# A change to a kernel

A Trainium2 kernel in Tile. Each change is traced through the code before it is run; then its result is given, and at the end why.

## The inputs

From the reference program:

~~~python
D_MODEL = 1024
BATCH = 1
SEQ = 1024
DEPTH = 2
N_MIXERS = 2
N_GLA = (DEPTH + 1) // 2
N_DIFF = DEPTH // 2
GLA_HEADS = 4
GLA_DK = D_MODEL // 2
GLA_DV = D_MODEL
GLA_HK = GLA_DK // GLA_HEADS
GLA_HV = GLA_DV // GLA_HEADS
GLA_GATE_RANK = 16
GLA_TAU = 16.0
GLA_CHUNK = 64
DIFF_HEADS = 8
DIFF_HEAD_DIM = D_MODEL // (2 * DIFF_HEADS)
Q_BLOCK = 128
D_FF = -(-8 * D_MODEL // (3 * 256)) * 256
NORM_EPS = 1e-6
SUBLN_EPS = 1e-5
kernel_name = "hybrid_gla_diffattn_swiglu"
_drawn_inputs = setup_inputs
def setup_inputs(seed: int = 0) -> dict:
    key = jax.random.key(seed)
    ks = jax.random.split(key, 20)
    D = D_MODEL
    def w(k, shape, fan_in):
        return jax.random.normal(k, shape, jnp.float32) * fan_in ** -0.5
    def gain(k, shape):
        return 1.0 + 0.02 * jax.random.normal(k, shape, jnp.float32)
    gla_in_w = 2 * GLA_DK + 2 * GLA_DV
    return {
        "x": jax.random.normal(ks[0], (BATCH, SEQ, D), jnp.float32),
        "gla_w_in": w(ks[1], (N_GLA, D, gla_in_w), D),
        "gla_w_gate_a": w(ks[2], (N_GLA, D, GLA_GATE_RANK), D),
        "gla_w_gate_b": w(ks[3], (N_GLA, GLA_GATE_RANK, GLA_DK), GLA_GATE_RANK),
        "gla_b_gate": 0.1 * jax.random.normal(ks[4], (N_GLA, GLA_DK), jnp.float32),
        "gla_norm": gain(ks[5], (N_GLA, GLA_HV)),
        "gla_w_out": w(ks[6], (N_GLA, GLA_DV, D), GLA_DV),
        "diff_w_in": w(ks[7], (N_DIFF, D, 3 * D), D),
        "diff_lam_q1": 0.1 * jax.random.normal(ks[8], (N_DIFF, DIFF_HEAD_DIM), jnp.float32),
        "diff_lam_k1": 0.1 * jax.random.normal(ks[9], (N_DIFF, DIFF_HEAD_DIM), jnp.float32),
        "diff_lam_q2": 0.1 * jax.random.normal(ks[10], (N_DIFF, DIFF_HEAD_DIM), jnp.float32),
        "diff_lam_k2": 0.1 * jax.random.normal(ks[11], (N_DIFF, DIFF_HEAD_DIM), jnp.float32),
        "diff_norm": gain(ks[12], (N_DIFF, 2 * DIFF_HEAD_DIM)),
        "diff_w_out": w(ks[13], (N_DIFF, D, D), D),
        "norm_mixer": gain(ks[14], (DEPTH, D)),
        "norm_ffn": gain(ks[15], (DEPTH, D)),
        "ffn_w_in": w(ks[16], (DEPTH, D, 2 * D_FF), D),
        "ffn_w_out": w(ks[17], (DEPTH, D_FF, D), D_FF),
        "norm_final": gain(ks[18], (D,)),
    }
def setup_inputs(seed=0):
    import zlib
    import numpy as np
    out = dict(_drawn_inputs(seed))
    spreads = {}
    factors = {'gla_norm': 3.797,
     'diff_lam_k1': 8.0,
     'diff_lam_q2': 8.0,
     'diff_norm': 6.419,
     'norm_ffn': 2.761,
     'norm_final': 2.902}
    for name, (base, spread) in spreads.items():
        noise = np.random.default_rng([zlib.crc32(name.encode()), seed]).standard_normal(out[name].shape)
        drawn = base * np.exp(spread * noise) if base else spread * noise
        out[name] = __import__('jax').numpy.asarray(drawn.astype(out[name].dtype))
    for name, factor in factors.items():
        out[name] = (out[name] * factor).astype(out[name].dtype)
    return out
~~~

## The kernel

This version passes the check below. Parts that the changes do not touch are left out, as marked.

~~~python
import math
from contextlib import ExitStack
import concourse.bass as bass
import concourse.tile as tile
from concourse import mybir
from concourse._compat import with_exitstack
F32 = mybir.dt.float32
F32R = mybir.dt.float32r
BF16 = mybir.dt.bfloat16
U8 = mybir.dt.uint8
AF = mybir.ActivationFunctionType
ALU = mybir.AluOpType
AX = mybir.AxisListType
P = 128
S = 1024
D = 1024
KD = D // P
NH = 2
HT = S // NH
# ... lines 20 to 25 left out
NG = 5
# ... lines 27 to 29 left out
def merge(main, filler):
    if not main:
        return list(filler)
    out, done = [], 0
    n, k = len(main), len(filler)
    for i, f in enumerate(main):
        out.append(f)
        upto = (i + 1) * k // n
        out.extend(filler[done:upto])
        done = upto
    return out
def emit(steps):
    for f in steps:
        f()
@with_exitstack
def trunk_kernel(ctx: ExitStack, tc: tile.TileContext, xT, gin, gv, ga, gb, gout,
# ... lines 46 to 49 left out
    xpool = ctx.enter_context(tc.tile_pool(name="xpool", bufs=1))
    hpool = ctx.enter_context(tc.tile_pool(name="hpool", bufs=1))
    tmp = ctx.enter_context(tc.tile_pool(name="tmp", bufs=2))
# ... lines 53 to 62 left out
    xt = [[xpool.tile([P, HT], F32, name=f"x{k}_{s}") for s in range(NH)] for k in range(KD)]
    def load_x(s, ks=range(KD)):
        for k in ks:
            nc.sync.dma_start(out=xt[k][s], in_=xT[k * P:(k + 1) * P, s * HT:(s + 1) * HT])
# ... lines 67 to 78 left out
    def lam_consts():
        lamb = tmp.tile([P, HT], F32, name="sq", bufs=2)[:, :256].rearrange("p (a b) -> p a b", a=4)
        nc.scalar.dma_start(out=lamb, in_=lamv.partition_broadcast(P))
        pr = tmp.tile([P, HT], F32, name="sq", bufs=2)[:, :128].rearrange("p (a b) -> p a b", a=2)
        for i in range(2):
            nc.vector.tensor_tensor(out=pr[:, i, :], in0=lamb[:, 2 * i, :], in1=lamb[:, 2 * i + 1, :], op=ALU.mult)
        nc.vector.reduce_sum(out=dots, in_=pr, axis=AX.X)
        nc.scalar.activation(out=dots, in_=dots, func=AF.Exp)
        nc.vector.tensor_tensor(out=neglam, in0=dots[:, 1:2], in1=dots[:, 0:1], op=ALU.subtract)
        nc.vector.tensor_scalar(out=neglam, in0=neglam, scalar1=-LAMBDA_INIT, scalar2=None, op0=ALU.add)
        nc.vector.tensor_scalar(out=gdiff, in0=vec[:, 42:43], scalar1=1.0 - LAMBDA_INIT, scalar2=None,
                                op0=ALU.mult)
    wpool = ctx.enter_context(tc.tile_pool(name="wpool", bufs=1))
    dram = ctx.enter_context(tc.tile_pool(name="dram", bufs=1, space=bass.MemoryType.DRAM))
    PS = {}
    def psum(pc, *pools):
        for name, bufs in pools:
            PS[name] = pc.enter_context(tc.tile_pool(name=name, bufs=bufs, space=bass.MemoryType.PSUM,
                                                     reuse_waits="tile"))
    def bank(name="A"):
        return PS[name].tile([P, HT], F32, name=f"ps{name}")
    turn = {"i": 3}
    def raw_w():
        return wpool.tile([P, 1024], F32, name="wraw", bufs=2)
    def w_set(i):
        return [wpool.tile([P, 1024], F32R, name=f"w{i}{c}") for c in "hl"]
    def load_w(src, sub=nc.vector.tensor_tensor):
        raw = raw_w()
        hi, lo = w_set(turn["i"])
        turn["i"] = (turn["i"] + 1) % NW
        nc.sync.dma_start(out=raw, in_=src)
        nc.scalar.copy(out=hi, in_=raw)
        tmp_last["w"] = sub(out=lo, in0=raw, in1=hi.bitcast(F32), op=ALU.subtract).ins
        return hi, lo
    def split(hi, lo, src):
        ins = nc.scalar.copy(out=hi, in_=src)
        nc.vector.tensor_tensor(out=lo, in0=src, in1=hi.bitcast(F32), op=ALU.subtract)
        return ins
    def mm3(ps, ahi, alo, bhi, blo, start, stop):
        mm(ps, ahi, bhi, start=start, stop=False)
        mm(ps, ahi, blo, start=False, stop=False)
        mm(ps, alo, bhi, start=False, stop=stop)
    tmp_last = {}
    def exp_ln_table():
        return tc.keep_in_program_order(nc.scalar.preload_act_table_set("natural_log_exp_and_others"))
    def scratch(name):
        return tmp.tile([P, HT], F32, name=name, bufs=2 if name == "sq" else 1)
    def rstd_of(sqsum, n, eps, pool, rs=None, t=None, c=slice(0, HT), parts=False):
        ps = bank(pool)[:, c]
        sqsum = sqsum[:, c]
        if parts:
            hi = tmp.tile([P, HT], F32R, name="sq", bufs=2)[:, c]
            lo = tmp.tile([P, HT], F32R, name="rs", bufs=1)[:, c]
            nc.scalar.copy(out=hi, in_=sqsum)
            nc.vector.tensor_tensor(out=lo, in0=sqsum, in1=hi.bitcast(F32), op=ALU.subtract)
            mm(ps, onesr, hi, start=True, stop=False)
            mm(ps, onesr, lo, start=False, stop=True)
# ... lines 136 to 138 left out
        rstd_chain(ps, rs, (t or scratch("sq"))[:, c], n, eps)
        return rs
    def rstd_chain(ps, rs, t, n, eps):
        nc.scalar.activation(out=rs, in_=ps, func=AF.Ln, scale=1.0 / n, bias=eps6 if eps == 1e-6 else eps5)
        tmp_last["rs"] = nc.scalar.activation(out=rs, in_=rs, func=AF.Exp, scale=-0.5).ins
        nc.vector.scalar_tensor_tensor(out=t, in0=ps, scalar=n * eps, in1=rs, op0=ALU.add, op1=ALU.mult)
        nc.vector.scalar_tensor_tensor(out=t, in0=t, scalar=-0.5 / n, in1=rs, op0=ALU.mult, op1=ALU.mult)
        nc.vector.scalar_tensor_tensor(out=rs, in0=t, scalar=1.5, in1=rs, op0=ALU.add, op1=ALU.mult)
    def squares(s, ks, acc=None, c=slice(0, HT)):
        for k in ks:
            sq = scratch("sq") if acc else scratch("sqacc")
            nc.scalar.activation(out=sq[:, c], in_=xt[k][s][:, c], func=AF.Square)
            if acc:
                tmp_last["sq"] = nc.vector.tensor_tensor(out=acc[:, c], in0=acc[:, c], in1=sq[:, c], op=ALU.add).ins
            acc = acc or sq
        return acc
    def rms_stats(s, rs=None):
        return rstd_of(squares(s, range(KD)), D, 1e-6, "A", rs)
    hh = [[None] * NH for _ in range(KD)]
    hl = [[None] * NH for _ in range(KD)]
    def norm_h(gcol, s):
        rs = rms_stats(s)
        for k in range(KD):
            t = tmp.tile([P, HT], F32, name="sq", bufs=2)
            nc.vector.scalar_tensor_tensor(out=t, in0=xt[k][s], scalar=vec[:, gcol + k:gcol + k + 1],
                                           in1=rs, op0=ALU.mult, op1=ALU.mult)
            hh[k][s] = hpool.tile([P, HT], F32R, name=f"hh{k}_{s}")
            hl[k][s] = hpool.tile([P, HT], F32R, name=f"hl{k}_{s}")
            split(hh[k][s], hl[k][s], t)
    def h_of(s):
        return [hh[k][s] for k in range(KD)], [hl[k][s] for k in range(KD)]
    def proj_half(w, s, ps, ks=range(KD)):
        hi, lo = w
        for k in ks:
            mm3(ps, hi[:, k * P:(k + 1) * P], lo[:, k * P:(k + 1) * P], hh[k][s], hl[k][s],
                k == 0, k == KD - 1)
    def out_half(wts, acts, s, m, ps=None):
        ps = bank() if ps is None else ps
        n = len(wts)
        for i, ((hi, lo), (ah, al)) in enumerate(zip(wts, acts)):
            mm3(ps, hi[:, m * P:(m + 1) * P], lo[:, m * P:(m + 1) * P], ah, al, i == 0, i == n - 1)
        nc.vector.tensor_tensor(out=xt[m][s], in0=xt[m][s], in1=ps, op=ALU.add)
    def first_weights(layer, s):
        w = []
        for i in range(2):
            raw = raw_w()
            nc.sync.dma_start(out=raw, in_=fin[layer, i * DFT])
            blk = []
            for j in range(2):
                hi, lo = [hpool.tile([P, HT], F32R, name=f"h{c}{2 * i + j}_{s}") for c in "hl"]
                split(hi, lo, raw[:, j * HT:(j + 1) * HT])
                blk += [(hi[:, o:o + P], lo[:, o:o + P]) for o in range(0, HT, P)]
            w.append(blk)
        return {"g": w[0], "u": w[1]}
    pcA = ExitStack()
    psum(pcA, ("A", 3), ("B", 5))
    with ExitStack() as pc:
        gp = pc.enter_context(tc.tile_pool(name="gp", bufs=1))
        spare = {"s": None, "i": 0}
        def work():
# ... lines 199 to 203 left out
            return hpool.tile([P, HT], F32, name="u", tag=f"h{'hl'[i % 2]}{i // 2}_{spare['s']}")
# ... lines 205 to 210 left out
        def load_gate():
            hi, lo = load_w(ga)
            v = lambda t: t.rearrange("p (k c) -> p k c", c=P)[:, :, 16:32]
            nc.vector.tensor_copy(out=v(hi), in_=v(lo))
            return hi
        def gate1_steps(w, s, ps):
            def one(k):
                for h in (hh[k][s], hl[k][s]):
                    mm(ps, w[:, k * P:(k + 1) * P], h, start=k == 0 and h is hh[k][s],
                       stop=k == KD - 1 and h is hl[k][s])
            return [lambda k=k: one(k) for k in range(KD)]
        scale = {}
        def first_tokens(k):
            x, g = xt[k][0], vec[:, k:k + 1]
            hh[k][0], hl[k][0] = [hpool.tile([P, HT], F32R, name=f"h{c}{k}_0") for c in "hl"]
            nc.scalar.mul(hh[k][0], x, g)
            nc.vector.scalar_tensor_tensor(out=hl[k][0], in0=x, scalar=g, in1=hh[k][0].bitcast(F32), op0=ALU.mult,
                                           op1=ALU.subtract)
            scale["acc"] = squares(0, [k], scale.get("acc"))
        def first_scale():
            acc = scale["acc"]
            ps = bank("B")[:, :CPH]
            for t in range(CPH):
                mm(ps[:, t:t + 1], acc[:, t * P:(t + 1) * P], ones[:, :1], start=True, stop=True)
            scale["row"] = rstd_of(acc, D, 1e-6, "B", hpool.tile([P, HT], F32, name="hl7_1"))
            scale["col"], t = [gp.tile([P, CPH], F32, name=f"scale{i}") for i in range(2)]
            rstd_chain(ps, scale["col"], t, D, 1e-6)
        def scaled(out, ps, s, f=None):
# ... lines 239 to 244 left out
            elif f is None:
# ... lines 246 to 252 left out
        def gate1(s):
            ps = bank()
            emit(gate1_steps(load_gate(), s, ps))
# ... lines 256 to 282 left out
        def norm_late():
            with tc.issue_after(tl["done", GH - 2].ins):
                norm_h(0, 1)
        def norm_early():
            with tc.issue_after(tl["done", NU - 2].ins):
                norm_h(16, 0)
        def qkv_steps(u):
            s, h = divmod(u, GH)
            steps = []
            def qk(which, idx):
                w = load_w(gin[idx])
                ps = bank()
                proj_half(w, s, ps)
                qk_out(which, u, ps)
            def vstep(t, c):
                if t == 0:
                    c["w"] = [load_w(gv[h, i]) for i in range(2)]
                if t % 2 == 0:
                    c["ps"] = bank()
# ... lines 302 to 304 left out
                for k in range(KD):
                    hi, lo = c["w"][k // 4]
                    j = (k % 4) * 256
                    mm3(ps, hh[k][s][:, o:o + P], hl[k][s][:, o:o + P], hi[:, j:j + 256], lo[:, j:j + 256],
                        k == 0, k == KD - 1)
# ... lines 310 to 326 left out
        def r_steps(u):
            s, h = divmod(u, GH)
            def rstep(vt):
                w = load_w(gin[8 + 2 * h + vt])
                ps = bank()
# ... lines 332 to 336 left out
        def unit_steps(u):
# ... lines 338 to 341 left out
            def gate():
                zp = bank("B")
# ... lines 344 to 351 left out
                nc.vector.scalar_tensor_tensor(out=gk, in0=zp, scalar=0.0, in1=e, op0=ALU.min, op1=ALU.subtract)
                bp = bank("B")
# ... lines 354 to 358 left out
            def level(m):
# ... lines 360 to 369 left out
                ps = bank("B")
                nc.vector.tensor_tensor(out=L1, in0=bv[:, :, 1, :], in1=mid, op=ALU.subtract)
                if m > 1:
                    nc.vector.tensor_tensor(out=L0, in0=mid, in1=bv[:, :, 0, :], op=ALU.subtract)
# ... lines 374 to 382 left out
                for t in range(CPH):
                    ns = slice(t * nb, (t + 1) * nb)
# ... lines 385 to 396 left out
            def diag():
                q, k = tl["q", u], tl["k", u]
                ps = bank("B")
                for t in range(CPH):
                    sl = slice(t * P, (t + 1) * P)
                    mm(ps[:, sl], k[:, sl], q[:, sl], start=True, stop=True)
                nc.vector.copy_predicated(out=at, mask=masks[0], data=ps)
            def kdec():
# ... lines 405 to 408 left out
                nc.vector.tensor_tensor(out=kd.rearrange("p (c t) -> p c t", t=P),
                                        in0=b3[:, :, P - 1:P].broadcast_to([P, CPH, P]), in1=b3, op=ALU.subtract)
                nc.scalar.activation(out=kd, in_=kd, func=AF.Exp)
                nc.vector.tensor_tensor(out=kd, in0=kd, in1=k, op=ALU.mult)
                tp = bank("B")
# ... lines 414 to 424 left out
            def state():
                kdT, last = c["kdT"], c["last"]
                for t in range(c["n"]):
                    if t % 2 == 0:
                        kv = bank("B")
# ... lines 430 to 438 left out
                    else:
                        nc.vector.scalar_tensor_tensor(out=st, in0=tl["s", h, cc], scalar=last[:, t:t + 1],
                                                       in1=kvp, op0=ALU.mult, op1=ALU.add)
                    tl["s", h, cc + 1] = st
            def outp(vt):
                ps = bank("B")
                vs = slice(vt * P, (vt + 1) * P)
                for t in range(CPH):
                    cc = s * CPH + t
                    sl = slice(t * P, (t + 1) * P)
# ... lines 449 to 454 left out
            def norm():
                for vt in range(2):
                    nc.scalar.activation(out=tl["r", u, vt], in_=tl["r", u, vt], func=AF.Silu)
                with tc.issue_after(exp_ln_table().ins):
                    norm2()
            def norm2():
                acc = tmp.tile([P, HT], F32, name="sqacc", bufs=1)
                sq = tmp.tile([P, HT], F32, name="sq", bufs=2)
                nc.scalar.activation(out=acc, in_=c["o", 0], func=AF.Square)
                nc.scalar.activation(out=sq, in_=c["o", 1], func=AF.Square)
                nc.vector.tensor_tensor(out=acc, in0=acc, in1=sq, op=ALU.add)
                rs = rstd_of(acc, 256, 1e-6, "B")
                for vt in range(2):
# ... lines 468 to 473 left out
                    tl["done", u] = split(oh, ol, o)
# ... lines 475 to 488 left out
        def out_steps(*us):
# ... lines 490 to 496 left out
            return [lambda m=m: one(m) for m in range(KD)]
        nc.scalar.preload_act_table_set("natural_log_exp_and_others")
        w0 = [load_gate()]
        for k in range(KD):
# ... lines 501 to 504 left out
        tmp_last["w0"] = tmp_last["w"]
        pss = [bank("A"), bank("B"), bank("B")]
        gate = gate1_steps(w0[0], 0, pss[0])
        for i, k in [(0, 0), (0, 1), (0, 2), (1, 0), (1, 1), (0, 3), (1, 2), (1, 3), (0, 4), (2, 0), (1, 4), (2, 1),
# ... lines 509 to 512 left out
            elif i == 0:
# ... lines 514 to 519 left out
        emit(qkv_steps(0))
        with tc.issue_after(tmp_last["w0"]):
# ... lines 522 to 528 left out
        for u in range(NU):
# ... lines 530 to 533 left out
            elif 0 < u < NU - 2:
# ... lines 535 to 537 left out
            spare["s"] = {0: 1, 1: 1, 2: 1, 4: 0, 5: 0, 6: 0}.get(u)
# ... lines 539 to 545 left out
            emit(merge(st, fill))
            if u == NU - 1:
                first0 = first_weights(0, 1)
        emit(out_steps(NU - 1))
    def swiglu(layer, gcol, first_w, last, first=0):
        a, b = first, 1 - first
        KH = KD // 2
        JS = range(KH)
        ND = 2
        tt = nc.vector.tensor_tensor
        with ExitStack() as pc:
            fp = pc.enter_context(tc.tile_pool(name=f"fp{layer}", bufs=1, reuse_waits="tile"))
            acts, W, st, B, c = {}, {0: first_w}, {}, {}, {}
            def ftile(name, shape=HT, dt=F32, bufs=1):
                return fp.tile([P, shape], dt, name=name, bufs=bufs)
            def blocks(hi, lo, n, o=0):
                return [(hi[:, o + j * P:o + (j + 1) * P], lo[:, o + j * P:o + (j + 1) * P]) for j in range(n)]
            def load_raw(i):
                raw = raw_w()
                nc.sync.dma_start(out=raw, in_=fin[layer, i])
                return raw
            def silu_tile():
                return wpool.tile([P, 1024], F32, name="w3l")[:, :HT]
            def split_blocks(i, raw):
                hi, lo = w_set(i)
                split(hi, lo, raw)
                return blocks(hi, lo, KD)
            def prep_gate(f):
                raw = load_raw(f)
                g = split_blocks(0, raw)
                W[f] = {"raw_g": raw, "A11": g[:KH], "A12": g[KH:]}
            def prep_up(f):
                w = W[f]
                rg = w["raw_g"]
                ru = load_raw(DFT + f)
                n = HT
                u = wpool.tile([P, 1024], F32R, name="w3h")
                split(u[:, :n], u[:, n:], ru[:, n:])
                w["A22"] = blocks(u[:, :n], u[:, n:], KH)
                tt(out=rg[:, :n], in0=rg[:, :n], in1=ru[:, :n], op=ALU.subtract)
                tt(out=ru[:, :n], in0=ru[:, :n], in1=ru[:, n:], op=ALU.add)
                tt(out=ru[:, n:], in0=ru[:, n:], in1=rg[:, :n], op=ALU.subtract)
                s12 = split_blocks(1, ru)
                tt(out=rg[:, n:], in0=rg[:, n:], in1=ru[:, n:], op=ALU.subtract)
                s34 = split_blocks(2, rg)
                w["S1"], w["S2"], w["S3"], w["S4"] = s12[:KH], s12[KH:], s34[:KH], s34[KH:]
            def prep_direct(f):
                W[f] = {"g": split_blocks(0, load_raw(f)), "u": split_blocks(1, load_raw(DFT + f))}
            def direct(f, s, ks, hs):
                pg, pu = bank("B"), bank("B")
                n = len(ks)
                for i, k in enumerate(ks):
                    for ps, w in ((pg, W[f]["g"]), (pu, W[f]["u"])):
                        mm3(ps, *w[k], *hs[k], i == 0, i == n - 1)
                return pg, pu
            def direct_out(f, s, pg, pu):
                sg = silu_tile()
                nc.scalar.activation(out=sg, in_=pg, func=AF.Silu)
                finish(f, s, sg, pu)
            def prod(ps, f, wn, bn, cont=False):
                for i, ((ah, al), (bh, bl)) in enumerate(zip(W[f][wn], B[bn])):
                    s = i == 0 and not cont
                    mm(ps, ah, bh, start=s, stop=False, skip_group_check=cont)
                    mm(ps, ah, bl, start=False, stop=False, skip_group_check=cont)
                    mm(ps, al, bh, start=False, stop=i == KH - 1, skip_group_check=cont)
            def p1(f):
                d = st[f] = {}
                d["A"] = bank("B")
                prod(d["A"], f, "A11", "B11")
                d["p1"] = tmp.tile([P, HT], F32, name="rs", bufs=1)
                tmp_last["p1"] = nc.scalar.copy(out=d["p1"], in_=d["A"]).ins
            def p2(f):
                d = st[f]
                prod(d["A"], f, "A12", "B21", cont=True)
                d["sg"] = silu_tile()
                nc.scalar.activation(out=d["sg"], in_=d["A"], func=AF.Silu)
            def p4(f):
                d = st[f]
                d["D"] = bank("B")
                prod(d["D"], f, "A22", "T4")
            def p6(f):
                d = st[f]
                d["B"] = bank("B")
                prod(d["B"], f, "S2", "T2")
                d["u2"] = scratch("sq")
                tt(out=d["u2"], in0=d["p1"], in1=d["B"], op=ALU.add)
            def p5(f):
                d = st[f]
                d["C"] = bank("B")
                prod(d["C"], f, "S1", "T1")
                d["p5"] = scratch("sqacc")
                tmp_last["p5"] = nc.scalar.copy(out=d["p5"], in_=d["C"]).ins
            def p7(f):
                d = st[f]
                prod(d["B"], f, "S3", "T3", cont=True)
                d["u3"] = scratch("sq")
                tt(out=d["u3"], in0=d["p1"], in1=d["B"], op=ALU.add)
                tt(out=d["p1"], in0=d["u3"], in1=d["D"], op=ALU.add)
                finish(f, a, d["p1"], d["sg"])
            def p3(f):
                d = st[f]
                prod(d["C"], f, "S4", "B22", cont=True)
                tt(out=d["u2"], in0=d["u2"], in1=d["C"], op=ALU.add)
# ... lines 649 to 702 stand in the diff
                op(out=s3, in0=a11, in1=a21, op=ALU.subtract)
                op(out=s2, in0=s1, in1=a11, op=ALU.subtract)
                op(out=s4, in0=a12, in1=s2, op=ALU.subtract)
                return raw, sm
            def chunk(g, i, loaded=None):
                raw, sm = loaded or chunk_load(g, i)
                w = SB[g, i] = {}
                def put(names, hi, lo, o, src):
                    n = len(names) * CW
                    ins = split(hi[:, o:o + n], lo[:, o:o + n], src)
                    for k, nm in enumerate(names):
                        w[nm] = blocks(hi, lo, 2, o + k * CW)
                    if names[0] == "S3":
                        tmp_last["S"] = ins.ins
                if g < NG - 1:
                    k = i % 2 * 2
                    put(("S3", "S2", "S4", "S1"), *w_set(k + 1), 0, sm)
                    put(("A11", "A12", "A22"), *w_set(k), 0, raw[:, CW:])
                else:
                    ws = w_set(i)
                    put(("A11", "A12"), *ws, 0, raw[:, CW:3 * CW])
                    put(("A22",), *t_tiles(4, i), 0, raw[:, 3 * CW:])
                    put(("S3", "S2"), *ws, HT, sm[:, :2 * CW])
                    put(("S4", "S1"), *[hpool.tile([P, HT], F32R, name=f"h{x}{i}_{b}") for x in "hl"], 0,
                        sm[:, 2 * CW:])
            PR = {1: ("A11", "B11", "u", ((0, a),)), 6: ("S2", "T2", "u", ((0, b),)), 7: ("S3", "T3", "u", ((4, b),)),
# ... lines 729 to 739 stand in the diff
                    bh, bl = bh[:, c], bl[:, c]
                    mm(ps, ah, bh, start=s, stop=False, skip_group_check=cont)
                    mm(ps, ah, bl, start=False, stop=False, skip_group_check=cont)
                    mm(ps, al, bh, start=False, stop=j == 1, skip_group_check=cont)
                for o, s in tg:
                    tt(out=xt[i + o][s][:, c], in0=xt[i + o][s][:, c], in1=ps, op=ALU.add)
            def direct_weights(half):
                w = [[], []]
                for f in range(2):
                    raw = raw_w()
                    nc.sync.dma_start(out=raw, in_=foutd[layer, f])
                    for mh in range(2):
                        k = 2 * mh + f
                        if half == a:
                            t = t_tiles(4, k)
                        else:
                            t = [hpool.tile([P, HT], F32R, name=f"h{x}{KH + k}_{b}") for x in "hl"]
                        split(*t, raw[:, mh * HT:(mh + 1) * HT])
                        w[mh].append(t)
                return w
            def direct_acts(s):
                for j in range(2):
                    if s == a:
                        hi, lo = [hpool.tile([P, HT], F32R, name=f"h{x}{j}_{a}") for x in "hl"]
                    else:
                        hi, lo = [ftile(f"e{2 * j + i}", dt=F32R) for i in range(2)]
                    raw = lo.bitcast(F32)
# ... lines 767 to 785 stand in the diff
                                               in1=c["rs"], op0=ALU.mult, op1=ALU.mult)
                return t
# ... lines 788 to 796 stand in the diff
                    h[KH + j] = [hpool.tile([P, HT], F32R, name=f"h{x}{KH + j}_{b}") for x in "hl"]
                    split(*h[KH + j], normed(KH + j, c["t2"][j]))
                c["t3"] = [t[:, o:o + HT] for t in w_temp(4) for o in (0, HT)]
                for j in JS:
                    h[j] = ftile(f"t3h{j}", dt=F32R), ftile(f"t4l{j}", dt=F32R)
                    split(*h[j], normed(j, c["t3"][j]))
# ... lines 803 to 814 stand in the diff
                    split(*B[f"T{n}"][j], c[f"t{n}"][j])
            prep_direct(1)
            h = [(hh[k][a], hl[k][a]) for k in range(KD)]
            B["B11"], B["B21"] = h[:KH], h[KH:]
            ps = [direct(0, a, range(KD), h)]
            c["rs"] = rms_stats(b, ftile(f"t2l{KH - 1}"))
            ps.append(direct(1, a, range(KD), h))
            h = norm_b()
            with tc.issue_after(tmp_last["rs"]):
                for f in range(ND):
                    direct_out(f, a, *ps[f])
            for f in (1, 0):
                direct_out(f, b, *direct(f, b, list(range(KH, KD)) + list(JS), h))
            prep_gate(ND)
            prep_up(ND)
            combos()
            t_split(2)
            p1(ND)
            p6(ND)
# ... lines 834 to 839 stand in the diff
                t_split(3)
            p4(ND)
            p7(ND)
            p3(ND)
            for f in list(range(ND + 1, DFT - 3)) + [DFT - 2, DFT - 1, DFT - 3]:
                prep_gate(f)
                prep_up(f)
# ... lines 847 to 868 stand in the diff
            order = sorted((7 * (4 * g + i) + at[n], g, i, n) for g in range(NG - 1) for i in range(4) for n in at)
            at = {1: 0, 6: 3, 7: 6, 4: 9, 2: 2}
            t0 = 7 * 4 * (NG - 1)
            order += sorted((t0 + 5 * i + at[n], NG - 1, i, n) for i in range(4) for n in at)
            pend = []
            for t, g, i, n in order:
                if n == 1:
# ... lines 876 to 888 stand in the diff
            assert not pend
            wd = direct_weights(b)
            with tc.issue_after(tmp_last["silu"]):
# ... lines 892 to 898 stand in the diff
        norm_h(8, 0)
        direct()
    swiglu(0, 16, first0, to_attention)
    pcA.close()
    with ExitStack() as pc:
        turn["i"] = 3
        ap = pc.enter_context(tc.tile_pool(name="ap", bufs=1, reuse_waits="tile"))
        psum(pc, ("S", 2), ("O", 1), ("C", 1), ("A", 2))
        ql = [[ap.tile([P, HT], F32R, name=f"ql{i}_{m}") for m in range(2)] for i in range(2)]
        for i in range(2):
            for m in range(2):
                nc.gpsimd.memset(ql[i][m][64:128, :].bitcast(F32), 0.0)
        tl = {}
        scale = 64 ** -0.5
        def dproj_steps(n):
            cq, ck, cv = {}, {}, {}
            def qstep(s):
                if "w" not in cq:
                    cq["w"] = load_w(din[n])
                ps = bank()
                proj_half(cq["w"], s, ps)
                for m in range(2):
                    src = ps[64 * m:64 * m + 64, :]
                    hi = ap.tile([P, HT], F32R, name=f"qh{m}", bufs=2)
                    nc.scalar.copy(out=hi[0:64, :], in_=src)
                    nc.scalar.copy(out=hi[64:128, :], in_=src)
                    nc.vector.tensor_tensor(out=ql[s][m][0:64, :], in0=src, in1=hi[0:64, :].bitcast(F32),
                                            op=ALU.subtract)
                    tl["q", n, s, m] = (hi, ql[s][m])
            def kstep(s):
                if "w" not in ck:
                    ck["w"] = load_w(din[DH + n])
                ps = bank()
                proj_half(ck["w"], s, ps)
                for m in range(2):
                    src = ps[64 * m:64 * m + 64, :]
                    kk = ap.tile([P, HT], F32R, name=f"kk{m}", bufs=3)
                    nc.scalar.copy(out=kk[0:64, :], in_=src)
                    nc.vector.tensor_tensor(out=kk[64:128, :], in0=src, in1=kk[0:64, :].bitcast(F32),
                                            op=ALU.subtract)
                    tl["k", n, s, m] = kk
            def vstep(t):
                if t == 0:
                    cv["w"] = [load_w(dv[n // 2, i]) for i in range(2)]
                    tl["v", n // 2] = ap.tile([P, 8, 256], F32, name="vd", bufs=1)
                if t % 2 == 0:
                    cv["ps"] = bank()
                ps = cv["ps"][:, (t % 2) * 256:(t % 2 + 1) * 256]
                s, o = t // CPH, (t % CPH) * P
                for k in range(KD):
                    hi, lo = cv["w"][k // 4]
                    j = (k % 4) * 256
                    mm3(ps, hh[k][s][:, o:o + P], hl[k][s][:, o:o + P], hi[:, j:j + 256], lo[:, j:j + 256],
                        k == 0, k == KD - 1)
                if t % 2 == 1:
                    nc.scalar.copy(out=tl["v", n // 2][:, t - 1:t + 1, :].rearrange("p a b -> p (a b)"),
                                   in_=cv["ps"])
            Q = [lambda s=s: qstep(s) for s in range(NH)]
            K = [lambda s=s: kstep(s) for s in range(NH)]
            V = [lambda t=t: vstep(t) for t in range(8)] if n % 2 == 0 else []
            return Q, K, V
        def att_steps(n, s):
            v = n % 2
            c = {}
            def scores(i):
                W = (i + 1) * P
                o = (i % CPH) * P
                sums = []
                for m in range(2):
                    qh, qlo = tl["q", n, s, m]
                    sp = PS["S"].tile([P, S], F32, name="sp")
                    for b in range((W + HT - 1) // HT):
                        w = min(HT, W - b * HT)
                        kk = tl["k", n, b, m]
                        out = sp[:, b * HT:b * HT + w]
                        lastb = b * HT + w == W
                        mm(out, qh[:, o:o + P], kk[:, :w], start=True, stop=False)
                        mm(out, qlo[:, o:o + P], kk[:, :w], start=False, stop=not lastb)
                        if lastb:
                            mm(sp[:, W - P:W], identb, cmask, start=False, stop=True)
                    mx = ap.tile([P, 1], F32, name="mx", bufs=4)
                    nc.vector.reduce_max(out=mx, in_=sp[:, :W], axis=AX.X)
# ... lines 981 to 992 left out
                nc.vector.scalar_tensor_tensor(out=p0[:, :W], in0=p1[:, :W], scalar=sums[1], in1=p0[:, :W],
                                               op0=ALU.mult, op1=ALU.add)
            def values(i):
# ... lines 996 to 998 left out
                for b0 in range(0, i + 1, 4):
                    nb = min(4, i + 1 - b0)
                    tp = bank("C")
# ... lines 1002 to 1004 left out
                if o == 0:
                    c["op"] = bank("O")
# ... lines 1007 to 1009 left out
            def dnorm():
                if (n, s) == (DH - 1, 0):
                    o, sq, rs, t = [hpool.tile([P, HT], F32, name=f"h{x}_0") for x in ("h4", "l4", "h5", "l5")]
                else:
                    o, rs, t = scratch("sqacc"), None, None
                    sq = scratch("sq")
                nc.scalar.copy(out=o, in_=c["op"])
                nc.scalar.activation(out=sq, in_=o, func=AF.Square)
                rs = rstd_of(sq, 128, 1e-5, "C", rs, t, parts=n < DH - 1)
                nc.vector.scalar_tensor_tensor(out=o, in0=o, scalar=gdiff, in1=rs, op0=ALU.mult, op1=ALU.mult)
                if n == DH - 1:
                    oh, ol = [hpool.tile([P, HT], F32R, name=f"h{x}{7 - s}_0") for x in "hl"]
                else:
                    i = 2 * s + 1 if n == DH - 2 else 2 * (n % 2) + s
                    oh, ol = [ap.tile([P, HT], F32R, name=f"do{x}{i}") for x in "hl"]
                split(oh, ol, o)
# ... lines 1026 to 1029 left out
        def dout_steps(ns, s, wout):
# ... lines 1031 to 1037 left out
                        wout["ps"] = PS["S"].tile([P, S], F32, name="sp")
                    ps = wout["ps"][:, m % 2 * HT:(m % 2 + 1) * HT]
                out_half([wout[n] for n in ns], [tl["on", n, s] for n in ns], s, m, ps)
            return [lambda m=m: one(m) for m in range(KD)]
# ... lines 1042 to 1044 left out
        w = [{} for _ in range(DH)]
# ... lines 1046 to 1066 left out
        emit([Qs[0][0], Ks[0][0]])
        with tc.issue_after(tmp_last["w"]):
            norm_h(8, 1)
        emit(Vs[0][:4])
        steps = [att_steps(*blk[0]) for blk in blocks]
        steps[0][0][0]()
        for i, (blk, fill, tail, after) in enumerate(blocks):
            sc, va, dn = steps[i]
            main = [sc[1], va[0], sc[2], va[1], sc[3], va[2]]
            if blk == (DH - 2, 1):
                emit(merge(main, fill) + [Ks[DH - 1][1], Qs[DH - 1][1]])
            else:
                emit(merge(main, fill))
            if i + 1 < len(blocks):
                steps[i + 1][0][0]()
            emit(tail + [va[3], dn] + after)
        first1 = first_weights(1, 0)
        norm_h(24, 1)
        emit(dout_steps(range(DH - 4, DH), 0, w[DH - 2]))
    def out_tiles():
        for i in range(2 * NW):
            yield wpool.tile([P, 1024], F32, name=f"w{i // 2}{'hl'[i % 2]}")
        for i in range(4, 2 * KD):
            yield hpool.tile([P, HT], F32, name=f"h{'hl'[i % 2]}{i // 2}_1")
    outs = out_tiles()
    def final(s, rs, c, pool):
        w = c.stop - c.start
        for k in range(KD):
# ... lines 1095 to 1097 left out
            x, y, g = xt[k][s][:, c], o[:, i:i + w], vec[:, 32 + k:33 + k]
# ... lines 1099 to 1107 left out
    def finish(direct, blocks):
        cols = slice(0, HT // 2), slice(HT // 2, HT)
        spare = [[hpool.tile([P, HT], F32, name=f"h{x}{k}_1") for x in "hl"] for k in range(2)]
        rs = rms_stats(1)
        direct()
        final(1, rs, slice(0, HT), range(KD))
        blocks(5)
        acc = squares(0, range(KD // 2, KD))
        blocks(3, cols[0])
        squares(0, range(KD // 2), acc, cols[0])
        blocks(3, cols[1])
        rs = [rstd_of(acc, D, 1e-6, "A", *spare[0], c=cols[0])]
        squares(0, range(KD // 2), acc, cols[1])
        rs.append(rstd_of(acc, D, 1e-6, "A", *spare[1], c=cols[1]))
        final(0, rs[0], cols[0], (1, 3, 5, 7))
        final(0, rs[1], cols[1], (1, 5))
    psum(ctx, ("B", 5), ("A", 3))
    swiglu(1, 24, first1, finish, first=1)
def _layout(i):
# ... lines 1127 to 1151 left out
    nd = NG * 4 * P
    w = fo[:, :nd].reshape(2, NG, 2, 2, P, 2, 4, P).transpose(0, 1, 6, 4, 5, 2, 3, 7)
    w = w.reshape(2, NG, 4, P, 4, 2 * P)[:, :, :, :, [2, 0, 1, 3], :]
    out["foutc"] = f(w.reshape(2, NG, 4, P, 1024))
# ... lines 1156 to 1158 left out
    for j, v in enumerate((a["norm_mixer"][0], a["norm_mixer"][1], a["norm_ffn"][0], a["norm_ffn"][1],
# ... lines 1160 to 1185 left out
~~~

## The check

Each version is built for the chip and then run in the instruction-level simulator with its race detector on. The run must end, and the outputs must be finite and agree with the reference within bounds. A version can fail by a data race, a semaphore race, a deadlock, NaN or inf, wrong values, a read of memory that it has not written, or a refusal by the build. The simulator fills memory that was never written with NaN and refuses most reads of bytes that still belong to an earlier tile. Tile gives a tile its slot at its first write; tiles of one tag take their slots in the order in which the code first writes them, while other ready work may be reordered; a deadlock over slots is found when the kernel is built.

## Change 1, to the kernel above

~~~diff
--- before.py
+++ after.py
@@ -649,54 +649,77 @@
                 tmp_last["silu"] = nc.scalar.activation(out=d["u2"], in_=d["u2"], func=AF.Silu).ins
                 tt(out=d["u3"], in0=d["u3"], in1=d["p5"], op=ALU.add)
                 finish(f, b, d["u3"], d["u2"])
+            def etile():
+                c["e"] = c.get("e", -1) + 1
+                return ftile(f"e{c['e'] % 4}")
+            def keep(g, o, t):
+                nc.sync.dma_start(out=stash[g][:, o * HT:(o + 1) * HT], in_=t)
             def finish(f, s, up, gate):
                 g, r = divmod(f, 4)
-                e = ftile(f"e{c.setdefault('e', 0) % 4}")
-                c["e"] += 1
+                j = r % 2
+                d = blk.setdefault((g, j), {})
+                if g < NG and r < 2 and s == b:
+                    if ("keep", g) not in blk:
+                        blk["keep", g] = ftile("raw0", 1024), ftile("raw1", 1024)
+                    d["B12"], d["T1"] = [t[:, j * HT:(j + 1) * HT] for t in blk["keep", g]]
+                    e = d["B12"]
+                else:
+                    e = etile()
                 tt(out=e, in0=up, in1=gate, op=ALU.mult)
-                o = (r // 2 * 2 + (s == b)) * 1024 + r % 2 * HT
-                nc.sync.dma_start(out=stash[g][:, o:o + HT], in_=e)
-            stash = [dram.tile([P, 4096], F32, name=f"stash{layer}_{g}") for g in range(NG + 1)]
-            X, SB = {}, {}
+                if g == NG:
+                    return keep(g, 2 * (s == b) + j, e)
+                put = lambda n, t: keep(g, 2 * NAMES.index(n) + j, t)
+                if s == a:
+                    d["ea"] = e
+                    put("B21" if r > 1 else "B11", e)
+                elif r < 2:
+                    tt(out=d["T1"], in0=e, in1=d["ea"], op=ALU.subtract)
+                    put("T1", d["T1"])
+                else:
+                    put("B22", e)
+                    tt(out=d["B12"], in0=e, in1=d["B12"], op=ALU.subtract)
+                    put("T3", d["B12"])
+                    t2, t4 = etile(), etile()
+                    tt(out=t2, in0=e, in1=d["T1"], op=ALU.subtract)
+                    put("T2", t2)
+                    tt(out=t4, in0=d["ea"], in1=t2, op=ALU.subtract)
+                    put("T4", t4)
+            stash = [dram.tile([P, 7168 if g < NG else 2048], F32, name=f"stash{layer}_{g}") for g in range(NG + 1)]
+            NAMES = ("B11", "T1", "T2", "B22", "B21", "T3", "T4")
+            X, SB, blk = {}, {}, {}
             def slots(g):
                 ft = lambda ns: [[ftile(f"t{n}{x}{j}", dt=F32R) for x in "hl"] for n in ns for j in JS]
                 ht = lambda ks, s: [[hpool.tile([P, HT], F32R, name=f"h{x}{k}_{s}") for x in "hl"] for k in ks]
                 if g % 2 == 0:
-                    t = ht(range(2, KD), a) + ft((2, 3))
-                    order = ("B11", "T3", "T2", "B22", "T1", "B21", "T4")
+                    t = ([[wpool.tile([P, 1024], F32R, name=f"w4{x}")[:, o:o + HT] for o in (0, HT)] for x in "hl"] +
+                         ht(range(2, 4), a) + ft((2,)) + ht(range(4, KD), a) + ft((3,))[:2])
                 else:
                     t = ht(range(KD), b) + ft((4,)) + ht(range(2), a)
-                    order = ("T2", "T3", "T4", "T1", "B22", "B21", "B11")
-                return {n: t[2 * i:2 * i + 2] for i, n in enumerate(order)}
+                return {n: t[2 * i:2 * i + 2] for i, n in enumerate(NAMES)}
             def stash_steps(g):
-                R = {}
-                sub = nc.gpsimd.tensor_tensor
-                def load():
-                    X[g] = slots(g)
-                    R.update(zip(("B11", "B12", "B21", "B22"),
-                                 [wpool.tile([P, 1024], F32, name=f"w4{x}") for x in "hl"] +
-                                 [ftile(f"raw{i}", 1024) for i in range(2)]))
-                    for i, n in enumerate(("B11", "B12", "B21", "B22")):
-                        nc.sync.dma_start(out=R[n], in_=stash[g][:, i * 1024:(i + 1) * 1024])
+                def load(names):
+                    X.setdefault(g, {})
+                    for n in names:
+                        X[g][n] = X["slots", g][n]
+                        for j in range(2):
+                            o = (2 * NAMES.index(n) + j) * HT
+                            nc.sync.dma_start(out=X[g][n][j][1].bitcast(F32), in_=stash[g][:, o:o + HT])
                 def sp(n, j):
                     def go():
-                        split(*X[g][n][j], R[n][:, j * HT:(j + 1) * HT])
+                        hi, lo = X[g][n][j]
+                        split(hi, lo, lo.bitcast(F32))
                     if g == 0:
                         return go()
                     with tc.issue_after(tmp_last["S"]):
                         go()
-                def comb(n, x, y):
-                    dst = {"T1": "B11", "T3": "B12", "T2": "B22", "T4": "B21"}[n]
-                    sub(out=R[dst], in0=R[x], in1=R[y], op=ALU.subtract)
-                    R[n] = R[dst]
+                def slot():
+                    X["slots", g] = slots(g)
                 sps = lambda n: [lambda j=j: sp(n, j) for j in range(2)]
-                return ([load] + sps("B11") + [lambda: comb("T1", "B12", "B11")] + sps("B22") +
-                        [lambda: comb("T3", "B22", "B12"), lambda: comb("T2", "B22", "T1")] + sps("T1") +
-                        sps("B21") + sps("T2") + [lambda: comb("T4", "B21", "T2")] + sps("T3") + sps("T4"))
+                return load, slot, sum([sps(n) for n in NAMES], [])
             def chunk_load(g, i):
                 raw, sm = raw_w(), ftile("sums", 1024)
                 nc.sync.dma_start(out=raw, in_=foutc[layer, g, i])
-                op = nc.gpsimd.tensor_tensor
+                op = tt if (g, i) < (0, 2) else nc.gpsimd.tensor_tensor
                 a21, a11, a12, a22 = [raw[:, k:k + CW] for k in range(0, 1024, CW)]
                 s3, s2, s4, s1 = [sm[:, k:k + CW] for k in range(0, 1024, CW)]
                 op(out=s1, in0=a21, in1=a22, op=ALU.add)
@@ -729,11 +752,15 @@
                   4: ("A22", "T4", "u", ((4, a),)), 5: ("S1", "T1", "v", ((4, b),)), 3: ("S4", "B22", "v", ((0, b),)),
                   2: ("A12", "B21", "w", ((0, a),))}
             PB = {}
-            def oprod(g, i, n, pools, c=slice(0, HT)):
+            def oprod(g, i, n, c=slice(0, HT)):
                 wn, xn, bk, tg = PR[n]
-                cont = n not in (1, 5, 2)
-                if not cont:
-                    PB[g, i, bk] = bank(pools[bk])
+                cont = n not in (1, 5)
+                if n == 2:
+                    PB[g, i, bk] = WB[i]
+                    if g < NG - 1:
+                        tg = ()
+                elif not cont:
+                    PB[g, i, bk] = bank("B")
                 ps = PB[g, i, bk][:, c]
                 for j, ((ah, al), (bh, bl)) in enumerate(zip(SB[g, i][wn], X[g][xn])):
                     s = j == 0 and not cont
@@ -767,19 +794,23 @@
                     nc.sync.dma_start(out=raw, in_=stash[NG][:, (s == b) * 1024 + j * HT:(s == b) * 1024 + (j + 1) * HT])
                     split(hi, lo, raw)
                     acts[4 * NG + j, s] = hi, lo
+            WB = {}
             def direct_outp(w, s, ms):
                 for m in ms:
-                    ps = bank()
+                    ps = bank("B" if s == a and m == 3 or s == a and m > 3 else "A")
                     o = m % 4 * P
                     for j, (hi, lo) in enumerate(w[m // 4]):
                         mm3(ps, hi[:, o:o + P], lo[:, o:o + P], *acts[4 * NG + j, s], j == 0, j == 1)
-                    tt(out=xt[m][s], in0=xt[m][s], in1=ps, op=ALU.add)
+                    if s == a and m < 4:
+                        WB[m] = ps
+                    else:
+                        tt(out=xt[m][s], in0=xt[m][s], in1=ps, op=ALU.add)
             def t_tiles(n, j):
                 if n == 1:
                     return [hpool.tile([P, HT], F32R, name=f"h{x}{j}_{b}") for x in "hl"]
                 return [ftile(f"t{n}{x}{j}", dt=F32R) for x in "hl"]
             def whole(t, k):
-                nc.gpsimd.tensor_tensor(out=t, in0=hh[k][a].bitcast(F32), in1=hl[k][a].bitcast(F32), op=ALU.add)
+                tt(out=t, in0=hh[k][a].bitcast(F32), in1=hl[k][a].bitcast(F32), op=ALU.add)
                 return t
             def normed(k, t):
                 nc.vector.scalar_tensor_tensor(out=t, in0=xt[k][b], scalar=vec[:, gcol + k:gcol + k + 1],
@@ -788,9 +819,6 @@
             def w_temp(i):
                 return [wpool.tile([P, 1024], F32, name=f"w{i}{x}") for x in "hl"]
             def norm_b():
-                with tc.issue_after(tmp_last["sq"]):
-                    c["t1"] = [whole(ftile(f"t4h{j}"), j) for j in JS]
-                    c["t4"] = [whole(ftile(f"t3l{j}"), KH + j) for j in JS]
                 h = {}
                 c["t2"] = [t[:, o:o + HT] for t in w_temp(2) for o in (0, HT)]
                 for j in JS:
@@ -803,12 +831,17 @@
                 B["B22"] = [h[KH + j] for j in JS]
                 return h
             def combos():
-                t1, t2, t3, t4 = c["t1"], c["t2"], c["t3"], c["t4"]
+                t1 = c["t1"] = [whole(ftile(f"t4h{j}"), j) for j in JS]
+                t2, t3 = c["t2"], c["t3"]
                 for j in JS:
                     tt(out=t1[j], in0=t3[j], in1=t1[j], op=ALU.subtract)
-                    nc.gpsimd.tensor_tensor(out=t3[j], in0=t2[j], in1=t3[j], op=ALU.subtract)
+                    tt(out=t3[j], in0=t2[j], in1=t3[j], op=ALU.subtract)
                     tt(out=t2[j], in0=t2[j], in1=t1[j], op=ALU.subtract)
-                    nc.gpsimd.tensor_tensor(out=t4[j], in0=t4[j], in1=t2[j], op=ALU.subtract)
+            def combos4():
+                t2 = c["t2"]
+                t4 = c["t4"] = [whole(ftile(f"t3l{j}"), KH + j) for j in JS]
+                for j in JS:
+                    tt(out=t4[j], in0=t4[j], in1=t2[j], op=ALU.subtract)
             def t_split(n):
                 B[f"T{n}"] = [t_tiles(n, j) for j in JS]
                 for j in JS:
@@ -834,6 +867,7 @@
             t_split(1)
             p2(ND)
             with tc.issue_after(tmp_last["p1"]):
+                combos4()
                 t_split(4)
             p5(ND)
             with tc.issue_after(tmp_last["p1"]):
@@ -847,22 +881,25 @@
                 p1(f)
                 p4(f)
                 if f == DFT - 3:
+                    load0, slot0, split0 = stash_steps(0)
+                    slot0()
+                    load0(NAMES[:1])
+                    emit(split0[:2])
                     direct_acts(a)
-                    s0 = stash_steps(0)
-                    s0[0]()
-                    c0 = chunk_load(0, 0)
                     wd = direct_weights(a)
                 p6(f)
                 p2(f)
                 for p in (p5, p7, p3) if f != DFT - 3 else (p7, p5, p3):
                     p(f)
+            load0(NAMES[1:])
+            c0 = chunk_load(0, 0)
+            direct_outp(wd, a, range(4))
             with tc.issue_after(tmp_last["p5"]):
+                emit(split0[2:4])
                 chunk(0, 0, c0)
-            emit(s0[1:12])
-            with tc.issue_after(tmp_last["p5"]):
-                direct_outp(wd, a, range(3))
-                emit(s0[12:])
-                direct_outp(wd, a, range(3, KD))
+                emit(split0[4:10])
+                direct_outp(wd, a, range(4, KD))
+                emit(split0[10:])
             chunk(0, 1)
             direct_acts(b)
             at = {1: 0, 5: 1, 6: 3, 3: 4, 2: 5, 7: 6, 4: 9}
@@ -876,13 +913,15 @@
                     M = 4 * g + i + 1
                     if i == 0 and g < NG - 1:
                         emit(pend)
-                        pend = stash_steps(g + 1)
+                        load, slot, pend = stash_steps(g + 1)
+                        slot()
+                        load(NAMES)
                         done = 0
                     if 1 < M < 4 * NG:
                         chunk(*divmod(M, 4))
-                oprod(g, i, n, {"u": "B", "v": "A", "w": "A"})
+                oprod(g, i, n)
                 if pend:
-                    done += 20
+                    done += 14
                     emit(pend[:done // 28])
                     pend = pend[done // 28:]
                     done %= 28
@@ -892,7 +931,7 @@
                 pre = exp_ln_table()
             with tc.issue_after(pre.ins):
                 last(lambda: direct_outp(wd, b, range(KD)),
-                     lambda n, *c: [oprod(NG - 1, i, n, {"v": "B"}, *c) for i in range(4)])
+                     lambda n, *c: [oprod(NG - 1, i, n, *c) for i in range(4)])
     def to_attention(direct, blocks):
         for n in (5, 3):
             blocks(n)
~~~

### Trace

1. Hunks, in order.
   - `finish`: forms T1..T4 itself; tags e0..e3, raw0, raw1; DRAM `stash` becomes 7168 wide (2048 for g = NG).
   - `slots`: one order `NAMES`; even g adds w4h and w4l.
   - `stash_steps`: loads straight into the lo tiles and splits in place.
   - `chunk_load`: DVE for (0,0) and (0,1).
   - `oprod`: all banks from "B"; n = 2 uses `WB[i]`.
   - `direct_outp`: fills `WB` for s == a, m < 4.
   - `whole`, `norm_b`, `combos`, `combos4`: moved to DVE and later.
   - Tail of the f loop, pend rate 20 to 14, `last` without the pools argument.

2. Sizes. D_FF = 2816, so DFT = 22, and NG = 5 covers f = 0..19, with 20 and 21 as the remainder. JS = range(4), ND = 2. The loop runs 3..18, 20, 21, 19.

3. Are the T formulas and stash columns right? The old offsets give B11 (r<2, a), B12 (r<2, b), B21 (r≥2, a), B22 (r≥2, b). The new code computes T1 = e - ea = B12 - B11; T3 = B22 - B12 in place; T2 = B22 - T1; T4 = ea - t2 with `ea` replaced by B21 at r≥2. These equal the old `comb` calls. Columns run to (2·6+1)·512+512 = 7168, exact. For g = NG, `2 * (s == b) + j` matches the read at `(s == b) * 1024 + j * HT`. Every name and j is written for g = 4: j=0 by f=16,18 and j=1 by f=17,19.

4. Can the e rotation overwrite a live tile? f=0,1 (a) take e0, e1; f=2 takes e2 (a), e3 (b), e0 (t2), e1 (t4). The earlier e0, e1 were last read by the T1 subtractions and their stash DMAs, already written in the code. Each r≥2 step takes four consecutive tags, all distinct, so `ea`, `e`, t2 and t4 coexist. f=16..18, then 20 and 21 (two tags each), then 19 keep this property. The b order 1, 0 only means raw0/raw1 are first written at j=1; each half is written before it is read. raw0/raw1 of g=4 stay live across 20 and 21, which touch neither.

5. Do the slot lists fill seven names? Even: 2 (w4) + 2 + 4 (t2) + 4 + 2 = 14 pairs; odd: 8 + 4 + 2 = 14. Each w4 tile holds hi and lo in its halves. `ft((3,))[:2]` leaves t3 j=2,3 tiles unwritten; with slots given at first write they take none.

6. In-place split: DMA fills `lo.bitcast(F32)`, ACT copies it to hi, DVE writes lo from lo minus hi. The overlap is exact, element on element, and the Trainium skill's VectorE page gives tensor_tensor no two-port mode, so the half-split hazard does not arise. The last writer of both matmul operands is an F32R output, as in `direct_acts`. The DMA has fp32 on both sides, so no cast is asked of SP.

7. Does any slot of X[0] have a pending reader? B11 goes to w4, last held by `c["t3"]`, read by `t_split(3)` at f=2. T1, B21, T3 take h2..h7 of a, read by p1/p2 of f=19; T2 and B22 take t2, read by p6(19); T4 takes t3, read by p7(19). `load0(NAMES[1:])` follows the loop. wd takes t4 after p4(19), acts take h0,h1 of a after p1(19).

8. `combos4` now reads `c["t2"]` (w2) after `prep_up(ND)` has asked for w2 through `split_blocks(2, rg)`. Is there a cycle? The w2 split waits on `combos4`, which needs only hh/hl of a and t2. Its `issue_after(tmp_last["p1"])` reaches ACT instructions alone, and p1 uses w0 and B11. p6, p2 and `t_split(1)` use w1, w0 and t1. S3 and S4 in w2 feed only p7 and p3, later. Other ready work may move ahead, so no cycle forms. The tag order t4h: t1 then T4, and t3l: t4 then T3, holds.

9. PSUM: WB[0..2] hold all three A banks and WB[3] one of five B banks, from `direct_outp(wd, a, range(4))` until oprod(4, i, 2). Does anyone need A meanwhile? Second-half direct products choose "B" (m > 3), every oprod that takes a new bank takes it from "B", and `norm_h`, `rms_stats` and the s == b products lie inside `last`, after the g=4 n=2 adds. B has four left: u lives offsets 0..9, v 1..4, at period 7, so at most u(i), u(i+1), v(i+1) = 3. The tile scheduler takes slots from a free pool, so the long-lived B tile does not block a turn. In `last`, four v banks fit.

10. Are the WB sums right? mm3 starts each bank with start at j == 0; oprod n=2 has `cont` true, hence start=False. By the Trainium skill's PSUM page such a matmul adds where the bit is set, and in this kernel only a start in that bank would clear it; no other tile shares it. For g<4 `tg = ()`; at g=4 ((0,a)) adds the total into xt[i][a] once, m = i. `last` runs only n=5 and 3, which the loop leaves out at g=4, so no double add occurs. The direct part for m<4 is left in WB and so is not lost.

11. pend: 14 splits, one per two products. g=0 has 27 products before (1,0,1), giving 378 // 28 = 13; the `emit(pend)` there flushes the last. Periods g=1 and g=2 have 28 products and g=3 has 29; 392 / 28 = 14, so `assert not pend` holds. At (g,0,1) T4 of X[g+1] waits on oprod(g-1,3,4), two time units later; that product depends on nothing in the new load.

12. Last group collisions: chunk(4,i) takes t4 tile i, held by X[3] B21 (n=2) and T3 (n=7), and h0..h3 of b, held by B11 (n=1) and T1 (n=5). chunk(4,0) is written before oprod(3,3,2); does that product need it? It uses SB[3,3] and X[3], both complete, so the wait is one-way. w4 of X[4] and h2,h3 of a (T1) are reused only by the output tiles. `final` is partly left out; w0..w4 give at least ten tiles before the hpool ones, and T1's remaining readers, `blocks(5)`, do not depend on an output tile.

13. wraw: wd's two raws now precede c0's, and both have their splits written before; no holder waits on c0. DVE replaces Pool for SBUF operands all starting at partition 0, so no quadrant mismatch arises. Tag sizes in `fp` do not change.

14. Forecast: no fault follows from the printed lines. The riskiest access is the long-held WB accumulation; it is closed by `ps = bank("B" if ... else "A")` together with `oprod` taking only "B". What remains uncertain is the builder's slot ordering for w2 and T4. A pass is expected.

Verdict before the run: it passes the check (chance of passing: 85 in 100).

### Result

The version deadlocked.

~~~text
DeadlockException: Deadlock detected!
Tile w4h_7584 (needed by I-7618, InstTensorCopy from kernel.py::114) is waiting for a slot of tag 'w4h' (without tag= or offset=, a tile's tag is its name) of pool 'wpool' (bufs=1); all of that tag's slots are held by w4h_7585.
Tile w4l_7586 (needed by I-7620, InstTensorCopy from kernel.py::114) is waiting for a slot of tag 'w4l' (without tag= or offset=, a tile's tag is its name) of pool 'wpool' (bufs=1); all of that tag's slots are held by w4l_7587.
Tile wraw_8111 (needed by I-8113, InstDMACopy from kernel.py::721) is waiting for a slot of tag 'wraw' (without tag= or offset=, a tile's tag is its name) of pool 'wpool' (bufs=2); all of that tag's slots are held by wraw_7967, wraw_8038.
Tile hl2_0_8189 (needed by I-8218, InstDMACopy from kernel.py::706) is waiting for a slot of tag 'hl2_0' (without tag= or offset=, a tile's tag is its name) of pool 'hpool' (bufs=1); all of that tag's slots are held by hl2_0_7589.
Tile hl3_0_8191 (needed by I-8219, InstDMACopy from kernel.py::706) is waiting for a slot of tag 'hl3_0' (without tag= or offset=, a tile's tag is its name) of pool 'hpool' (bufs=1); all of that tag's slots are held by hl3_0_7591.
Tile t2l0_8193 (needed by I-8220, InstDMACopy from kernel.py::706) is waiting for a slot of tag 't2l0' (without tag= or offset=, a tile's tag is its name) of pool 'fp0' (bufs=1); all of that tag's slots are held by t2l0_7593.
Tile t2l1_8195 (needed by I-8221, InstDMACopy from kernel.py::706) is waiting for a slot of tag 't2l1' (without tag= or offset=, a tile's tag is its name) of pool 'fp0' (bufs=1); all of that tag's slots are held by t2l1_7595.
Tile t2l2_8197 (needed by I-8222, InstDMACopy from kernel.py::706) is waiting for a slot of tag 't2l2' (without tag= or offset=, a tile's tag is its name) of pool 'fp0' (bufs=1); all of that tag's slots are held by t2l2_7597.
[cut]
~~~

## Trying a fix

w4h_7584 waits for the one slot held by w4h_7585, and w4l_7586 for that of w4l_7587: four tiles where two were meant. For even g, `slots` now calls `wpool.tile` inside `for o in (0, HT)`, so the hi half and the lo half of each B11 pair belong to different tiles of one tag. The load first writes lo, in 7585; line 114 of `split` then copies it into hi, in 7584. But 7585 is freed only after the subtract and matmuls that need hi: a cycle. Step 5 counted one tile. The printed wraw, hl2_0, hl3_0 and t2l waits look downstream, as B11 feeds the first product; the list is cut. One tile per tag must give both halves; `w_set(4)` makes those F32R tiles. `w_temp` users already slice this way.

~~~diff
--- before.py
+++ after.py
@@ -692,5 +692,5 @@
                 ht = lambda ks, s: [[hpool.tile([P, HT], F32R, name=f"h{x}{k}_{s}") for x in "hl"] for k in ks]
                 if g % 2 == 0:
-                    t = ([[wpool.tile([P, 1024], F32R, name=f"w4{x}")[:, o:o + HT] for o in (0, HT)] for x in "hl"] +
+                    t = ([[v[:, o:o + HT] for o in (0, HT)] for v in w_set(4)] +
                          ht(range(2, 4), a) + ft((2,)) + ht(range(4, KD), a) + ft((3,))[:2])
                 else:
~~~

Each w4 tag now gets one tile per even group, so lo and hi share a slot and the split waits only for its load. The slot count stays 14 pairs and no bytes are added. The remaining risk is a fault hidden behind the first: later waits on X[2] slots, or the long-held `WB` banks. Recounting their readers shows each written without need of the waiting load, so a pass is likelier than not. Chance of passing: 83 in 100.

The patched version passed the check.

The run confirms the cause: with one `w4` tile per tag the slots are ordered, and the later waits go too; no run was made on a chip. The patch cures the fault for the check. It adds no ordering edge and gives up no part of the change. `w_temp(4)` would give the same halves, but as F32 tiles, so `w_set(4)` fits the F32R operands directly.

## Why change 1 failed

The rule that decides the case: a tile takes its slot at its first write, as the check says, and a live tile keeps it until its last use. `wpool` is opened with `bufs=1`, and the `w4` tiles ask for no other count, as `wraw` does with `bufs=2`. So two live tiles of tag `w4h`, or of tag `w4l`, cannot coexist, however little of each is sliced.

Before the change, `load` made one whole tile per letter for the raw data, and hi and lo of every pair were tiles of different tags.

On a chip. The build stops while the instructions are being ordered, so no program exists and nothing reaches a chip.

On a chip. The build stops while the instructions are being ordered, so no program exists and nothing reaches a chip.

The trace in hindsight. Step 5 went wrong: "Each w4 tile holds hi and lo in its halves." It read the slices `[:, o:o + HT]` as two views of one tile and did not count the calls. The pair count of 14 was right and hid this.

Step 6 then examined the in-place split for overlap and VectorE modes, but did not ask which of hi and lo takes a slot first. Step 7 asked only about the earlier holder of w4, `c["t3"]`, not about a second new tile of the same tag. Step 14's "no fault follows from the printed lines" was therefore false as well, and its remaining doubt, over w2 and T4, lay elsewhere.

Step 12 also claimed too much in "reused only by the output tiles": in layer 0, where a is 0, `norm_h(8, 0)` in `to_attention` takes the tags of h2 and h3 of a again. This did no harm, because the `blocks(n)` calls that read T1 are written before it.

The printed code showed the right form beside the wrong one: `w_temp` makes its tiles first, and `norm_b` slices them in `[t[:, o:o + HT] for t in w_temp(2) for o in (0, HT)]`.

To carry over. When a change slices a tile inside a comprehension, count how many times the `tile()` call itself runs and compare that with the tag's `bufs`. If two of those tiles need one slot, check whether any use of the tile that takes it first is, or waits for, the first write of the other, directly or through other instructions.
